# A change to a kernel

A Trainium2 kernel in raw Bass. Each change is traced through the code before it is run; then its result is given, and at the end why.

## The inputs

From the reference program:

~~~python
D_MODEL = 1024
BATCH = 1
SEQ = 512
DEPTH = 2
BLOCK = 128
A_WIDTH = D_MODEL // 2
A_HEAD_DIM = 64
A_HEADS = A_WIDTH // A_HEAD_DIM
A_KV_HEADS = A_HEADS // 4
WINDOW = 128
B_WIDTH = D_MODEL - A_WIDTH
SSM_GROUP = 16
SSM_GROUPS = B_WIDTH // SSM_GROUP
SSM_STATE = 64
DT_MIN = 0.001
DT_MAX = 0.1
C_WIDTH = D_MODEL
C_HEADS = A_HEADS
C_HEAD_DIM = C_WIDTH // C_HEADS
C_KV_HEADS = C_HEADS // 4
IDX_HEADS = 8
IDX_DIM = 64
TOPK_MAX = 256
NUM_BUCKETS = 32
REL_MAX_DIST = 1024
EPS = 1e-6
NEG_INF = -1e30
EVEN_SPLITS = (A_WIDTH, A_KV_HEADS * A_HEAD_DIM, A_KV_HEADS * A_HEAD_DIM, A_WIDTH, B_WIDTH, B_WIDTH)
ODD_SPLITS = (C_WIDTH, C_KV_HEADS * C_HEAD_DIM, C_KV_HEADS * C_HEAD_DIM, C_WIDTH,
              IDX_HEADS * IDX_DIM, IDX_DIM, IDX_HEADS)
N_EVEN = (DEPTH + 1) // 2
N_ODD = DEPTH // 2
HEAD_DIM = 64
N_HEADS_TOTAL = D_MODEL // HEAD_DIM
N_MEM_HEADS = 4
N_MIX_HEADS = N_HEADS_TOTAL - N_MEM_HEADS
D_MIX = N_MIX_HEADS * HEAD_DIM
MEM_TOKENS = 256
D_FF = 2816
def setup_inputs(seed=0):
    out = dict(first_inputs(seed))
    for name, value in second_inputs(seed + 1).items():
        if name != "x":
            out[name + "_2"] = value
    return out
def setup_inputs(seed=0):
    import zlib
    import numpy as np
    out = dict(_drawn_inputs(seed))
    spreads = {}
    factors = {'norm_g': 3.103,
     'ev_q_norm_g': 8.0,
     'ev_k_norm_g': 8.0,
     'ev_sinks': 4.864,
     'ev_ssm_log_dt': 3.827,
     'ev_ssm_a_re': 200.0,
     'ev_ssm_a_im': 3.757,
     'ev_ssm_b_re': 4.757,
     'ev_ssm_b_im': 4.728,
     'ev_ssm_c_re': 4.676,
     'ev_ssm_c_im': 4.864,
     'ev_glu_b': 8.0,
     'od_q_norm_g': 8.0,
     'od_k_norm_g': 8.0,
     'norm_mem_2': 4.65,
     'conv_b_2': 18.815,
     'norm_ffn_2': 3.645,
     'b_forget_2': 54.024}
    for name, (base, spread) in spreads.items():
        noise = np.random.default_rng([zlib.crc32(name.encode()), seed]).standard_normal(out[name].shape)
        drawn = base * np.exp(spread * noise) if base else spread * noise
        out[name] = __import__('jax').numpy.asarray(drawn.astype(out[name].dtype))
    for name, factor in factors.items():
        out[name] = (out[name] * factor).astype(out[name].dtype)
    return out
~~~

## The kernel

This version passes the check below. Parts that the changes do not touch are left out, as marked.

~~~python
import math
from contextlib import ExitStack
import numpy as np
import concourse.bass as bass
from concourse import mybir
F32 = mybir.dt.float32
F32R = mybir.dt.float32r
BF16 = mybir.dt.bfloat16
I32 = mybir.dt.int32
ALU = mybir.AluOpType
ACT = mybir.ActivationFunctionType
P = 128
S = 512
T = S // P
# ... lines 15 to 18 left out
BIG = 3e38
MAGIC = 12582912.0
AH, AD, AKV = 8, 64, 2
CH, CD, CKV = 8, 128, 2
IH, ID = 8, 64
# ... lines 24 to 26 left out
FH, FD = 12, 64
LO = 96
# ... lines 29 to 33 left out
C_NORM_G, C_MIX, C_MEM, C_FFN, C_GLU, C_SKIP, C_EQ, C_EK, C_OQ, C_OK = 0, 16, 32, 48, 64, 72, 76, 77, 78, 79
# ... lines 35 to 41 left out
    def at(self, n):
        return self.base + n
# ... lines 44 to 48 left out
    def at(self, n):
        return self.base + n
class Weights:
# ... lines 52 to 78 left out
    def split(self, pool, until):
        for n in range(self.cut, min(len(self.slots), until + SPLIT)):
            kk, nn, _ = self.slots[n]
# ... lines 82 to 94 left out
    def parts(self, n):
        kk, nn, _ = self.slots[n]
        view = lambda t: t[:, n % SPLIT, 0:kk * nn].rearrange("p (k n) -> p k n", k=kk)
        return view(self.hi), view(self.lo)
def block_kernel(nc, t, out):
    ctx = ExitStack()
    with ctx:
# ... lines 102 to 120 left out
        AW, CW, FW = AH * AD, CH * CD, FH * FD
# ... lines 122 to 151 left out
        w_mem_k, w_mem_v, w_q, w_k, w_v, w_qm, w_out = ([0, 0] for _ in range(7))
# ... lines 153 to 158 left out
        for layer in range(2):
# ... lines 160 to 166 left out
            w_qm[layer] = wide(w_in, 3 * FW + (FH if layer == 0 else 0), 256)
# ... lines 168 to 190 left out
        ps = ctx.enter_context(nc.psum_tensor("ps", [P, 8, 512], F32))
# ... lines 192 to 254 left out
        class Seam:
# ... lines 256 to 302 left out
            def scalar(self, act):
                link = linker(act, act_link)
                normed = self.normed
                def scaled(tile):
# ... lines 307 to 313 left out
                    act.activation(seam_stat[:, 1, tile:tile + 1], seam_stat[:, 0, tile:tile + 1], ACT.Sqrt, scale=1.0 / D,
                                   bias=eps_col[:, 0:1]).then_inc(self.rooted.s, 1)
                    act.wait_ge(self.inverted.s, self.inverted.at(tile + 1))
                    act.activation(normed[:, tile % 2, :], h[:, tile, :], ACT.Copy,
                                   scale=seam_stat[:, 2, tile:tile + 1]).then_inc(self.scaled.s, 1)
                def hi(half):
                    for k in range(4, KD):
                        act.wait_ge(self.turned.s, self.turned.at(4 * half + k // 2 + 1))
                        act.activation(self.x(x_hi, k, half), self.bank(k), ACT.Copy,
                                       scale=col[:, self.gain + k:self.gain + k + 1]).then_inc(self.hi_ready.s, 1)
# ... lines 324 to 365 left out
        class EvenLayer:
# ... lines 367 to 369 left out
            def __init__(self):
# ... lines 371 to 400 left out
                self.L, self.PT = place("a_L", 76, [P, 4, 2 * P]), place("a_PT", 80, [P, 2, 7 * P])
# ... lines 402 to 416 left out
                self.inv_ready, self.spread, self.spread_free, self.scored, self.logged, self.expd = (
                    sem("a_" + n) for n in ("inv_ready", "spread", "spread_free", "scored", "logged", "expd"))
# ... lines 419 to 474 left out
            def load_more(self, sp):
# ... lines 476 to 478 left out
                sp.dma_start(neg_sink[:, :], t["ev_sinks"].to_broadcast([P, AH])).then_inc(self.sink_in, 16)
# ... lines 480 to 482 left out
            def tensor(self, pe):
# ... lines 484 to 532 left out
                def outputs(k):
# ... lines 534 to 540 left out
                    for d in range(self.Q):
                        for b in range(4):
                            r = slice(32 * b, 32 * b + 32)
                            pe.matmul(ps[r, y, d * P:S], self.tm[r, k, d, :], self.u[r, k, 0:S - d * P], start=d == 0, stop=False,
                                      skip_group_check=True)
                    pe.wait_ge(self.X_ready, k + 1)
                    for s in range(self.Q):
                        for part in range(2):
                            for b in range(4):
                                c0 = 128 * k + 32 * b
                                mm = pe.matmul(ps[32 * b:32 * b + 32, y, s * P + 1:(s + 1) * P], self.ca[:, s + 1, part, c0:c0 + 32],
                                               self.X[k][part][:, b * P:b * P + P - 1], start=False, stop=s == 3 and part == 1,
                                               skip_group_check=True)
# ... lines 554 to 562 left out
                def spread(i):
# ... lines 564 to 567 left out
                    for tile in range(T):
                        for e in range(2):
                            c = 12 * tile + 2 * i + e
                            mm = pe.matmul(ps[64 * e:64 * e + 64, 2 + 4 * (i % 2), tile * P:(tile + 1) * P],
                                           self.inv[:, c:c + 1].to_broadcast([P, 64]), ident[:, :], start=True, stop=True)
# ... lines 573 to 616 left out
            def keys(self, qb):
                return max(qb - 1, 0), qb + 1
            def attend(self, pe):
                def scores(s):
                    pair, qb = self.steps[s]
                    k0, k1 = self.keys(qb)
# ... lines 623 to 627 left out
                    for e in range(2):
                        r = slice(64 * e, 64 * e + 64)
                        pe.matmul(ps[:, e, 0:(k1 - k0) * P], self.q[r, pair, qb * P:(qb + 1) * P], self.k[r, pair // 2, k0 * P:k1 * P],
                                  start=True, stop=True).then_inc(self.scored, 1)
                def turn(s):
                    _, qb = self.steps[s]
                    k0, k1 = self.keys(qb)
# ... lines 635 to 638 left out
                    for e in range(2):
                        pe.wait_ge(self.scaled, 2 * s + e + 1)
                        for i in range(k1 - k0):
                            c0 = e * (k1 - k0) * P + i * P
                            mm = pe.transpose(ps[:, 2 + 2 * (s % 2), c0:c0 + P], self.L[:, (2 * s + e) % 4, i * P:(i + 1) * P], ident[:, :])
                    mm.then_inc(self.turned, 1)
                def values(pair):
# ... lines 646 to 649 left out
                    for kb in range(T):
                        n = P if kb == T - 1 else 2 * P
                        for e in range(2):
                            mm = pe.matmul(ps[64 * e:64 * e + 64, 3, kb * P:kb * P + n], self.v[:, kb, kv * AD:(kv + 1) * AD],
                                           self.PT[:, e, 2 * kb * P:2 * kb * P + n], start=kb == 0, stop=kb == T - 1, skip_group_check=True)
# ... lines 655 to 714 left out
            def scalar(self, act):
# ... lines 716 to 730 left out
                def tables(k):
                    act.wait_ge(self.turns_ready, k + 1)
                    act.activation(self.cs[:, 1, k, :], self.cs[:, 0, k, :], ACT.Sin, scale=6.283185)
                    link(act.activation(self.cs[:, 0, k, :], self.cs[:, 0, k, :], ACT.Abs))
                    act.activation(self.cs[:, 0, k, :], self.cs[:, 0, k, :], ACT.Sin, scale=-6.283185,
                                   bias=pih_col[:, 0:1]).then_inc(self.table_ready, 1)
# ... lines 737 to 753 left out
                act.activation(self.R[:, 12, :], self.R[:, 11, :], ACT.Sin, scale=6.283185)
                act.activation(self.R[:, 13, :], self.R[:, 11, :], ACT.Sin, scale=3.1415925).then_inc(self.sin_ready, 1)
# ... lines 756 to 799 left out
                act.activation(self.inv[:, :], ps[:, 6, 0:T * 12], ACT.Sqrt, bias=eps_col[:, 0:1]).then_inc(self.root_ready, 1)
# ... lines 801 to 820 left out
            def soft(self, act):
                def probs(s):
                    pair, qb = self.steps[s]
                    k0, k1 = self.keys(qb)
                    w = (k1 - k0) * P
                    for e in range(2):
                        hd = 2 * pair + e
                        x, y = self.stat[:, (2 * s + e) % 4, :], self.L[:, (2 * s + e) % 4, 0:w]
                        act.wait_ge(self.logged, 2 * s + e + 1)
                        act.activation(x[:, 3:4], neg_sink[:, hd:hd + 1], ACT.Exp, scale=-1.0, bias=x[:, 0:1])
                        act.activation(y, y, ACT.Exp, scale=-1.0, bias=x[:, 0:1], accum_out=x[:, 1:2]).then_inc(self.expd, 1)
                def copy(s):
                    pair, qb = self.steps[s]
                    k0, k1 = self.keys(qb)
# ... lines 835 to 848 left out
                def glu(n):
# ... lines 850 to 855 left out
                    act.activation(dst[:, i, :], ps[:, 7 - 2 * (n % 2), :], ACT.Identity,
                                   bias=col[:, C_GLU + n:C_GLU + n + 1]).then_inc(self.glu_ready, 1)
# ... lines 858 to 876 left out
            def vector(self, dve):
# ... lines 878 to 946 left out
                def times(dst, src, re, im, sign):
                    by_h = lambda x: x.unsqueeze(1).unsqueeze(3).to_broadcast([P, 2, ST, GH])
# ... lines 949 to 964 left out
                for k in range(4):
                    w = self.cs[:, 0, k, :]
                    by_j = lambda x: x.rearrange("p (b c) -> p b c", b=4)
                    link(dve.tensor_tensor(by_j(w), self.time[:, :].unsqueeze(1).to_broadcast([P, 4, self.C]),
                                           par[:, 1, 4 * k:4 * k + 4].unsqueeze(2).to_broadcast([P, 4, self.C]), ALU.mult))
# ... lines 970 to 979 left out
                def chunk_states(k):
# ... lines 981 to 997 left out
                    for src, dst in ((t0, e0), (t2, e1)):
                        for b in range(4):
                            j = 4 * k + b
                            ins = dve.tensor_tensor_scan(by_j(dst)[:, b, :], par[:, 6, j:j + 1].to_broadcast([P, self.C]), by_j(src)[:, b, :],
# ... lines 1002 to 1039 left out
            def weigh(self, dve):
                link = linker(dve, dve_link)
                def logits(s):
                    pair, qb = self.steps[s]
                    k0, k1 = self.keys(qb)
# ... lines 1045 to 1047 left out
                    for e in range(2):
                        hd, u = 2 * pair + e, (2 * s + e) % 4
                        if s >= 2:
                            dve.wait_ge(self.turned, s - 1)
                        dve.wait_ge(self.scored, 2 * s + e + 1)
                        dve.tensor_tensor_reduce(out=self.L[:, u, 0:w], in0=ps[:, e, 0:w], in1=self.window[:, hd, w - 1::-1],
                                                 scale=-AD ** -0.5, scalar=neg_sink[:, hd:hd + 1], op0=ALU.add, op1=ALU.min,
                                                 accum_out=self.stat[:, u, 0:1]).then_inc(self.logged, 1)
                def scaled(s):
                    pair, qb = self.steps[s]
                    k0, k1 = self.keys(qb)
# ... lines 1059 to 1064 left out
                    for e in range(2):
                        dve.tensor_scalar(self.L[:, u + e, 0:w], self.L[:, u + e, 0:w], x[:, e, 2:3], None, ALU.mult).then_inc(self.scaled, 1)
# ... lines 1067 to 1114 left out
        def at_a(name, kb, shape, dt=F32):
            return nc.alloc_sbuf_tensor_at(name, shape, dt, offset=arena_at + int(kb * KB))
        def at(name, kb, shape, dt=F32):
            return at_a(name, 10 + kb, shape, dt)
        class OddLayer:
# ... lines 1120 to 1129 left out
            def __init__(self, seam, out_):
# ... lines 1131 to 1141 left out
                self.L, self.PT = place("od_L", 82, [P, 4, S]), place("od_PT", 56, [P, 28 * P])
# ... lines 1143 to 1150 left out
                self.scored, self.logged, self.expd, self.scaled = (sem("o_" + n) for n in ("scored", "logged", "expd", "scaled"))
# ... lines 1152 to 1164 left out
                self.steps = [(hd, qb) for hd in range(CH) for qb in range(T)]
                quarters = [(self.gate_unit + 4 + i // 4, 2 * (i % 4)) for i in range(16)]
                self.fill = {}
                for hd, at_ in enumerate(self.FILL):
                    for qb in at_:
                        self.fill[T * hd + qb] = quarters.pop(0)
# ... lines 1171 to 1177 left out
            def sync(self, sp):
# ... lines 1179 to 1181 left out
                for hd in range(CH):
                    if hd == 0:
                        sp.wait_ge(self.evacuated, 4)
                    if hd >= 2:
                        sp.wait_ge(self.logged, T * (hd - 1))
                    sp.dma_start(self.far[:, hd % 2, :], bass.AP(bias_rows, hd * BX + 1, [[1, P], [1, S]])).then_inc(self.far_in[hd % 2], 16)
                    if hd % 2 == 1:
                        W.load(sp, w_od_gate + hd // 2)
            def tensor(self, pe):
# ... lines 1191 to 1227 left out
                def spread(i):
# ... lines 1229 to 1233 left out
                    pe.matmul(ps[:, 4 + i % 4, :], ident[:, i:i + 1].to_broadcast([P, P]), self.inv[:, :],
# ... lines 1235 to 1263 left out
            def attend(self, pe):
                def scores(u):
                    hd, qb = self.steps[u]
# ... lines 1267 to 1272 left out
                    mm = pe.matmul(ps[:, u % 3, 0:w], self.qk[:, 2 + hd, qb * P:(qb + 1) * P], self.qk[:, hd // 4, 0:w],
# ... lines 1274 to 1276 left out
                    mm.then_inc(self.scored, 1)
                def turn(u):
                    _, qb = self.steps[u]
# ... lines 1280 to 1282 left out
                    for i in range(qb + 1):
                        mm = pe.transpose(ps[:, 4 + u % 2, i * P:(i + 1) * P], self.L[:, u % 4, i * P:(i + 1) * P], ident[:, :])
                    mm.then_inc(self.turned, 1)
                def values(hd):
                    pe.wait_ge(self.copied, T * (hd + 1))
                    if hd >= 1:
                        pe.wait_ge(self.freed, hd)
                    kv = hd // 4
                    for kb in range(T):
                        c0 = (13 * (hd % 2) + 4 * kb) * P
                        mm = pe.matmul(ps[:, 6, kb * P:S], self.v[:, kb, kv * CD:(kv + 1) * CD], self.PT[:, c0:c0 + S - kb * P],
                                       start=kb == 0, stop=kb == T - 1, skip_group_check=True)
# ... lines 1295 to 1299 left out
                for u in range(n):
                    hd, qb = self.steps[u]
# ... lines 1302 to 1313 left out
                    if qb == 0 and hd > 0:
                        values(hd - 1)
# ... lines 1316 to 1326 left out
            def scalar(self, act):
# ... lines 1328 to 1341 left out
                def seen(n):
                    qb, _ = self.pairs[n]
# ... lines 1344 to 1354 left out
                keys = done(self.ki_unit)
                act.activation(self.ki[0:ID, :], keys[0:ID, :], ACT.Copy)
                act.activation(self.ki[ID:2 * ID, :], keys[0:ID, :], ACT.Copy)
                act.activation(self.raw_wi[ID:ID + IH, :], keys[ID:ID + IH, :], ACT.Copy).then_inc(self.evacuated, 1)
                act.wait_ge(self.wi_turned, 1)
                act.activation(self.wi[:, :, :], ps[:, 3, 0:T * IH].rearrange("p (t c) -> p t c", t=T), ACT.Copy,
                               scale=(IH * ID) ** -0.5).then_inc(self.wi_ready, 1)
# ... lines 1362 to 1373 left out
                act.activation(self.inv[0:10, :], ps[0:10, 3, :], ACT.Sqrt, bias=eps_col[0:10, 0:1]).then_inc(self.root_ready, 1)
# ... lines 1375 to 1379 left out
            def soft(self, act):
                def probs(u):
                    _, qb = self.steps[u]
                    w = (qb + 1) * P
                    x, y = self.stat[:, u % 4, :], self.L[:, u % 4, 0:w]
                    act.wait_ge(self.logged, u + 1)
                    act.activation(y, y, ACT.Exp, scale=-1.0, bias=x[:, 0:1], accum_out=x[:, 1:2]).then_inc(self.expd, 1)
                def copy(u):
                    hd, qb = self.steps[u]
                    if hd >= 2 and qb == 0:
                        act.wait_ge(self.summed, hd - 1)
                    act.wait_ge(self.turned, u + 1)
                    c0 = (13 * (hd % 2) + qb) * P
# ... lines 1393 to 1410 left out
            def vector(self, dve):
# ... lines 1412 to 1426 left out
                def best(qb):
                    work = self.scores_of(qb)
                    link(dve.max(self.top[:, :], work))
                    link(dve.match_replace(out=work, in_to_replace=self.top[:, :], in_values=work, imm_value=-BIG))
# ... lines 1431 to 1434 left out
                def rank(n):
                    for _ in range(n):
# ... lines 1437 to 1454 left out
            def weigh(self, dve):
                link = linker(dve, dve_link)
                def logits(u):
                    hd, qb = self.steps[u]
# ... lines 1459 to 1461 left out
                    dve.wait_ge(self.scored, u + 1)
                    if qb == 0:
                        dve.wait_ge(self.far_in[hd % 2], 16 * (hd // 2 + 1))
                    dve.tensor_tensor_reduce(out=self.L[:, u % 4, 0:w], in0=ps[:, u % 3, 0:w], in1=self.far[:, hd % 2, w - 1::-1],
                                             scale=-CD ** -0.5, scalar=BIG, op0=ALU.add, op1=ALU.min,
                                             accum_out=self.stat[:, u % 4, 0:1]).then_inc(self.logged, 1)
                def scaled(u):
                    _, qb = self.steps[u]
# ... lines 1470 to 1473 left out
                    dve.tensor_scalar(self.L[:, u % 4, 0:w], self.L[:, u % 4, 0:w], x[:, 2:3], None, ALU.mult).then_inc(self.scaled, 1)
                def finish(hd):
                    dve.wait_ge(self.summed, hd + 1)
                    if hd >= 4:
                        dve.wait_ge(self.gated, 4)
                    g = self.gate[:, hd, :]
                    hi, lo = self.operand(hd)
# ... lines 1481 to 1501 left out
        vm = [at_a(f"vm{l}", 4 + 4 * l, [P, 2, MH * FD]) for l in range(2)]
        normed = at("normed", 48, [P, 2, D])
        class Memory:
# ... lines 1505 to 1520 left out
            def scalar(self, act):
                link = linker(act, act_link)
                for i in range(2):
                    act.wait_ge(self.arrived[i], 16)
                    link(act.activation(normed[:, i, :], self.tiles[:, i, :], ACT.Square, accum_out=seam_stat[:, 0, i:i + 1]))
                    act.activation(seam_stat[:, 1, i:i + 1], seam_stat[:, 0, i:i + 1], ACT.Sqrt, scale=1.0 / D,
                                   bias=eps_col[:, 0:1]).then_inc(self.rooted, 1)
                    act.wait_ge(self.inverted, i + 1)
                    act.activation(self.tiles[:, i, :], self.tiles[:, i, :], ACT.Copy,
                                   scale=seam_stat[:, 2, i:i + 1]).then_inc(self.scaled, 1)
                for k in range(4, KD):
                    act.wait_ge(self.turned, k // 2 + 1)
                    act.activation(self.hi[0][:, k, :], self.bank(k), ACT.Copy, scale=self.gain(0, k)).then_inc(self.hi_ready, 1)
# ... lines 1534 to 1584 left out
        class Mixer:
            SEQ = (0, 1, "m0", "m1", 2, 3, 4, 5)
            N = 8 * T
            def __init__(self, layer):
                self.layer = layer
                name = f"mix{layer}_"
                q_, k_ = (at(name + n, kb, [P, 6, S]) for n, kb in (("q", 0), ("k", 12)))
                self.q, self.k = q_, k_
                self.v = at(name + "v", 24, [P, T, FH * FD])
                self.qm = at(name + "qm", 36, [P, 2, S])
                self.o_hi, self.o_lo = at(name + "o_hi", 0, [P, 6, S], F32R), at(name + "o_lo", 12, [P, 6, S], F32R)
                self.m_hi, self.m_lo = at(name + "m_hi", 36, [P, 2, S], F32R), at(name + "m_lo", 40, [P, 2, S], F32R)
                self.PT = at(name + "PT", 48, [P, 2, T, S])
                self.L = at(name + "L", 64, [P, 4, S])
                self.stat = at(name + "stat", 78.75, [P, 4, 4])
                if layer == 0:
                    self.c32, self.cum = at("cum32", 44, [LO + FH, S]), at("cum", 72, [LO + FH, S], F32R)
                    self.fz, self.fa = at("forget_logit", 74, [FH, S]), at("forget_soft", 76, [FH, S])
                    self.sel32, self.sel = at("sel32", 78, [LO + FH, FH]), at("sel", 78.25, [LO + FH, FH], F32R)
                    self.b_f = at("b_f", 78.5, [FH, 1])
                    self.tables_in, self.soft_ready, self.cum_ready = sem("forget_in"), sem("forget_soft"), sem("cum_ready")
                else:
                    self.tmp, self.mask = at("rope_tmp", 44, [P, 2, S]), at("dilated_mask", 72, [P, S])
                    self.cos, self.sin = at("rope_cos", 74, [P, S]), at("rope_sin", 76, [P, S])
                    self.tables_in, self.swapped, self.swap_free, self.roped = (sem(n) for n in ("rope_in", "swapped", "swap_free", "roped"))
                n = 2 * self.N
                self.scored, self.logged, self.expd, self.scaled = (tally("mix_" + x, n) for x in ("scored", "logits", "probs", "scaled"))
                self.turned, self.copied = tally("mix_turned", n), tally("mix_copied", n)
                self.summed, self.freed = tally("mix_values", 16), tally("mix_freed", 8)
                wq, wk, wv, wqm = w_q[layer], w_k[layer], w_v[layer], w_qm[layer]
                b = []
                for slot, dst, bank in ((wq[0], q_, 4), (wk[0], k_, 6)):
                    for j in range(2):
                        b.append((slot, "turned", j, bank + j, dst[:, j, :]))
                if layer == 0:
                    b.append((w_forget, "forget", 0, 0, None))
                for tile in range(T):
                    b.append((wv[0], "tokens", tile, 1 + tile, self.v[:, tile, 0:256]))
                self.prelude = len(b)
                self.first_v = self.prelude - T
                def turned(slot, dst, j0):
                    for j in range(2):
                        b.append((slot, "turned", j, 6 + j, dst[:, j0 + j, :]))
                def tokens(slot, i):
                    for tile in range(T):
                        b.append((slot, "tokens", tile, 6 + tile % 2, self.v[:, tile, 256 * i:256 * i + 256]))
                turned(wqm, self.qm, 0)
                turned(wq[1], q_, 2)
                turned(wk[1], k_, 2)
                tokens(wv[1], 1)
                turned(wq[2], q_, 4)
                turned(wk[2], k_, 4)
                tokens(wv[2], 2)
                self.blocks = b
                self.evacuated = tally("mix_evacuated", len(b))
                last_of = [m == len(b) - 1 or b[m + 1][0] != b[m][0] for m in range(len(b))]
                self.ends = last_of
                self.told = [sum(not e for e in last_of[4:m + 1]) for m in range(len(b))]
                self.block_done = tally("mix_block", self.told[-1])
                self.made = {}
                for m, (slot, kind, j, _, _) in enumerate(b):
                    self.made[slot, j] = m
                self.fill = []
                for m in range(self.prelude, len(b)):
                    if b[m][1] == "tokens":
                        self.fill.append((m, 0, KD))
                    else:
                        self.fill += [(m, 0, KD // 2), (m, KD // 2, KD)]
                self.steps = [(i, p, qb) for i, p in enumerate(self.SEQ) for qb in range(T)]
                self.swaps, self.turned_by_act = {}, {}
                self.rope_tiles = []
                if layer == 1:
                    for i in range(2):
                        self.rope_tiles += [(q_, i, self.made[wq[0], i]), (k_, i, self.made[wk[0], i])]
                    for i in (1, 2):
                        for dst, w in ((q_, wq), (k_, wk)):
                            for j in range(2):
                                m = self.made[w[i], j]
                                step = [f[0] for f in self.fill].index(m) + 1
                                self.swaps[step] = len(self.rope_tiles)
                                self.turned_by_act[m] = len(self.rope_tiles)
                                self.rope_tiles.append((dst, 2 * i + j, m))
                def operand(k):
                    if k < 6:
                        return self.o_hi[:, k, :], self.o_lo[:, k, :]
                    return self.m_hi[:, k - 6, :], self.m_lo[:, k - 6, :]
                w = w_out[layer]
                self.out = Out([[w, w + 1], [w + 2, w + 3]], out_groups, operand, [(6, 7, 0, 1), (2, 3, 4, 5)],
# ... lines 1673 to 1678 stand in the diff
                    j = int(p[1])
                    c = 128 * j + 64 * e
                    return self.qm[r, j, :], km[self.layer][r, j, :], lambda kb: vm[self.layer][:, kb, c:c + 64]
                c = 128 * p + 64 * e
                return self.q[r, p, :], self.k[r, p, :], lambda kb: self.v[:, kb, c:c + 64]
            def sync(self, sp):
                if self.layer == 0:
                    sp.dma_start(self.b_f[:, :], t["b_forget_2"].rearrange("a h -> h a")).then_inc(self.tables_in, 16)
                    sp.dma_start(self.sel32[:, :], t["c_sel_twice"]).then_inc(self.tables_in, 16)
                else:
                    for dst, src in ((self.cos, "c_rope_cos"), (self.sin, "c_rope_sin"), (self.mask, "c_dilated")):
                        sp.dma_start(dst[:, :], t[src]).then_inc(self.tables_in, 16)
            def dense(self, pe, m, k0, k1):
                slot, kind, j, bank, _ = self.blocks[m]
                if k0 == 0:
                    if j == 0:
                        pe.wait_ge(W.split_done, slot + 1)
                    before = [i for i in range(m) if self.blocks[i][3] == bank]
                    if before:
                        pe.wait_ge(self.evacuated.s, self.evacuated.at(before[-1] + 1))
                hi, lo = W.parts(slot)
                for k in range(k0, k1):
                    if kind == "tokens":
                        mm = product(pe, ps[:, bank, 0:256], [v[:, k, :] for v in (hi, lo)], [v[:, k, j * P:(j + 1) * P] for v in xs],
                                     k == 0, k == KD - 1, True)
                    else:
                        mm = product(pe, ps[:, bank, :], [v[:, k, j * P:(j + 1) * P] for v in (hi, lo)], [v[:, k, :] for v in xs],
                                     k == 0, k == KD - 1, False)
                if k1 == KD:
                    mm.then_inc(W.used if self.ends[m] else self.block_done.s, 1)
            def tensor(self, pe):
# ... lines 1710 to 1715 stand in the diff
                            pe.wait_ge(self.evacuated.s, self.evacuated.at(self.made[w_qm[layer], j] + 1))
                            pe.wait_ge(memory.evacuated, 4 * layer + 4)
                        elif layer == 0:
                            pe.wait_ge(self.evacuated.s, self.evacuated.at(self.made[w_k[layer][p // 2], p % 2] + 1))
                        else:
                            place = [(id(d), tile) for d, tile, _ in self.rope_tiles].index((id(self.k), p))
                            pe.wait_ge(self.roped, place + 1)
                    if s == 0:
                        pe.wait_ge(self.evacuated.s, self.evacuated.at(self.first_v + 1))
                        if layer == 0:
                            pe.wait_ge(self.cum_ready, 1)
# ... lines 1727 to 1743 stand in the diff
                        pe.wait_ge(self.evacuated.s, self.evacuated.at(self.first_v + 3))
                    for e in range(2):
                        pe.wait_ge(self.scaled.s, self.scaled.at(2 * s + e + 1))
                        if s >= 1:
                            pe.wait_ge(self.copied.s, self.copied.at(2 * (s - 1) + e + 1))
                        for i in range(self.keys(p, qb)):
                            mm = pe.transpose(ps[:, 2 + e, i * P:(i + 1) * P], self.L[:, (2 * s + e) % 4, i * P:(i + 1) * P], ident[:, :])
                        mm.then_inc(self.turned.s, 1)
                def values(i):
                    p = self.SEQ[i]
                    mem = isinstance(p, str)
                    if not mem:
                        pe.wait_ge(self.evacuated.s, self.evacuated.at(self.made[w_v[layer][p // 2], T - 1] + 1))
                    pe.wait_ge(self.copied.s, self.copied.at(2 * T * (i + 1)))
                    if i >= 1:
                        pe.wait_ge(self.freed.s, self.freed.at(i))
                    kt = 2 if mem else T
                    for kb in range(kt):
                        a = 0 if mem else kb * P
                        for e in range(2):
                            mm = pe.matmul(ps[64 * e:64 * e + 64, 4, a:S], self.head(p, e)[2](kb), self.PT[:, e, kb, a:S],
                                           start=kb == 0, stop=kb == kt - 1, skip_group_check=True)
                            if kb == kt - 1:
                                mm.then_inc(self.summed.s, 1)
                for m in range(4, self.prelude):
                    self.dense(pe, m, 0, KD)
                if layer == 0:
                    self.dense(pe, *self.fill[0])
                scores(0)
                if layer == 1:
                    self.dense(pe, *self.fill[0])
                for s in range(self.N):
                    if s + 1 < self.N:
                        scores(s + 1)
                    if s + 1 < len(self.fill):
                        self.dense(pe, *self.fill[s + 1])
                    elif s == self.N - 5:
                        pe.wait_ge(W.split_done, out_.slots[0][0] + 1)
                        pe.wait_ge(self.freed.s, self.freed.at(6))
                        pe.wait_ge(self.evacuated.s, self.evacuated.at(len(self.blocks) - 1))
                        out_.part(pe, 0, 0, 0, (0, 1))
                    elif s == self.N - 4:
                        out_.part(pe, 0, 0, 0, (2, 3))
                    elif s == self.N - 3:
                        pe.wait_ge(self.evacuated.s, self.evacuated.at(len(self.blocks)))
                        out_.part(pe, 0, 0, 1, (0, 1))
                    elif s == self.N - 2:
                        out_.part(pe, 0, 0, 1, (2, 3))
                    elif s == self.N - 1:
                        pe.wait_ge(self.logged.s, self.logged.at(2 * self.N))
                        out_.part(pe, 0, 0, 2)
                    if s % T == 0 and s > 0:
                        values(s // T - 1)
                    turn(s)
                out_.part(pe, 0, 0, 3).then_inc(W.used, 1)
                values(7)
                pe.wait_ge(W.split_done, out_.slots[0][1] + 1)
                pe.wait_ge(self.freed.s, self.freed.at(7))
                for tile in range(T):
                    out_.part(pe, 0, 1, tile, (4, 6, 7))
                pe.wait_ge(self.freed.s, self.freed.at(8))
                for tile in range(T):
                    out_.part(pe, 0, 1, tile, (5,)).then_inc(out_.summed.s if tile < T - 1 else W.used, 1)
            def scalar(self, act):
                link = linker(act, act_link)
                def swap(i, x):
                    if i >= 1:
                        act.wait_ge(self.swap_free, i)
                    for q in range(4):
                        ins = act.activation(ps[32 * q:32 * q + 32, 5, :], x[32 * (q ^ 1):32 * (q ^ 1) + 32, :], ACT.Copy,
                                             scale=1.0 if q % 2 else -1.0)
                    ins.then_inc(self.swapped, 1)
                def evacuate(m):
                    slot, kind, j, bank, dst = self.blocks[m]
                    if m < 4:
                        act.wait_ge(W.used, slot + 1)
                    elif self.ends[m]:
                        act.wait_ge(W.used, slot + 1)
                    else:
                        act.wait_ge(self.block_done.s, self.block_done.at(self.told[m]))
                    if kind == "forget":
                        act.wait_ge(self.tables_in, 32)
                        act.activation(self.fz[:, :], ps[0:FH, bank, :], ACT.Identity, bias=self.b_f[:, 0:1]).then_inc(self.evacuated.s, 1)
                        act.wait_ge(self.evacuated.s, self.evacuated.at(m + 1))
                        link(act.activation(self.fa[:, :], self.fz[:, :], ACT.Abs))
                        link(act.activation(self.fa[:, :], self.fa[:, :], ACT.Exp, scale=-1.0))
                        act.activation(self.fa[:, :], self.fa[:, :], ACT.Ln, bias=1.0).then_inc(self.soft_ready, 1)
                    else:
                        if m in self.turned_by_act:
                            swap(self.turned_by_act[m], ps[:, bank, :])
                        act.activation(dst, ps[:, bank, 0:dst.shape[1]], ACT.Copy).then_inc(self.evacuated.s, 1)
                def probs(s):
                    _, p, qb = self.steps[s]
                    w = self.keys(p, qb) * P
                    for e in range(2):
                        u = (2 * s + e) % 4
                        act.wait_ge(self.logged.s, self.logged.at(2 * s + e + 1))
                        act.activation(self.L[:, u, 0:w], self.L[:, u, 0:w], ACT.Exp, scale=-1.0, bias=self.stat[:, u, 0:1],
                                       accum_out=self.stat[:, u, 1:2]).then_inc(self.expd.s, 1)
                def copy(s):
                    i, p, qb = self.steps[s]
                    n = self.keys(p, qb)
                    if i >= 1 and qb == 0:
                        act.wait_ge(self.summed.s, self.summed.at(2 * i))
                    for e in range(2):
                        act.wait_ge(self.turned.s, self.turned.at(2 * s + e + 1))
                        act.activation(self.PT[:, e, 0:n, qb * P:(qb + 1) * P],
                                       ps[:, 2 + e, 0:n * P].rearrange("p (k q) -> p k q", q=P), ACT.Copy).then_inc(self.copied.s, 1)
                for m in range(self.prelude):
                    evacuate(m)
                    if self.layer == 1 and 1 <= m < 5:
                        dst, tile, made = self.rope_tiles[m - 1]
                        act.wait_ge(self.evacuated.s, self.evacuated.at(max(made, 1) + 1))
                        swap(m - 1, dst[:, tile, :])
                probs(0)
                for s in range(self.N):
                    if s + 1 < self.N:
                        probs(s + 1)
                    if s + 1 < len(self.fill) and self.fill[s + 1][2] == KD:
                        evacuate(self.fill[s + 1][0])
                    copy(s)
            def vector(self, dve):
                link, layer = linker(dve, dve_link), self.layer
                def logits(s):
                    _, p, qb = self.steps[s]
                    w = self.keys(p, qb) * P
                    if isinstance(p, str):
                        bias = causal[:, 0:w]
                    elif layer == 0:
                        bias = by_x(causal, qb, w)
                    else:
                        bias = by_x(self.mask, qb, w)
                    for e in range(2):
                        u = (2 * s + e) % 4
# ... lines 1878 to 1884 stand in the diff
                    w = self.keys(p, qb) * P
                    for e in range(2):
                        u = (2 * s + e) % 4
                        dve.wait_ge(self.expd.s, self.expd.at(2 * s + e + 1))
                        link(dve.reciprocal(self.stat[:, u, 2:3], self.stat[:, u, 1:2]))
                        dve.tensor_scalar(self.L[:, u, 0:w], self.L[:, u, 0:w], self.stat[:, u, 2:3], None, ALU.mult).then_inc(self.scaled.s, 1)
                def finish(i):
                    p = self.SEQ[i]
                    dve.wait_ge(self.summed.s, self.summed.at(2 * (i + 1)))
                    hi, lo = self.out.operand(6 + int(p[1]) if isinstance(p, str) else p)
                    link(dve.tensor_copy(hi, ps[:, 4, :]))
                    dve.tensor_tensor(lo, ps[:, 4, :], hi.bitcast(F32), ALU.subtract).then_inc(self.freed.s, 1)
                def rope(i):
                    dst, tile, m = self.rope_tiles[i]
                    x, tmp = dst[:, tile, :], self.tmp[:, i % 2, :]
                    dve.wait_ge(self.swapped, i + 1)
                    dve.wait_ge(self.evacuated.s, self.evacuated.at(m + 1))
                    dve.tensor_tensor(tmp, ps[:, 5, :], self.sin[:, :], ALU.mult).then_inc(self.swap_free, 1)
                    link(dve.tensor_tensor(x, x, self.cos[:, :], ALU.mult))
                    dve.wait_ge(self.swap_free, i + 1)
                    dve.tensor_tensor(x, x, tmp, ALU.add).then_inc(self.roped, 1)
                if layer == 0:
                    fz, fa, cum, c32 = self.fz, self.fa, self.cum, self.c32
                    dve.wait_ge(self.tables_in, 32)
                    dve.tensor_copy(self.sel[:, :], self.sel32[:, :])
                    link(dve.memset(c32[:, :], 0.0))
                    link(dve.tensor_copy(cum[:, :], c32[:, :]))
                    dve.wait_ge(self.soft_ready, 1)
                    link(dve.scalar_tensor_tensor(fz[:, :], fz[:, :], 0.0, fa[:, :], ALU.min, ALU.subtract))
                    link(dve.memset(fa[:, :], 1.0))
                    link(dve.tensor_tensor_scan(c32[0:FH, :], fa[:, :], fz[:, :], 0.0, ALU.mult, ALU.add))
                    link(dve.tensor_scalar(c32[0:FH, :], c32[0:FH, :], -FD ** 0.5, None, ALU.mult))
                    link(dve.tensor_copy(cum[0:FH, :], c32[0:FH, :]))
                    dve.tensor_tensor(cum[LO:LO + FH, :], c32[0:FH, :], cum[0:FH, :].bitcast(F32), ALU.subtract).then_inc(self.cum_ready, 1)
                else:
                    dve.wait_ge(self.tables_in, 48)
                    for i in range(4):
                        rope(i)
                logits(0)
                for s in range(self.N):
                    scaled(s)
                    if s + 1 < self.N:
                        logits(s + 1)
                    if s in self.swaps:
                        rope(self.swaps[s])
                    if s % T == 1 and s > T:
                        finish(s // T - 1)
                finish(7)
                for tile in range(T):
                    self.out.add(dve, 0, tile)
        class ConvFFN:
            def __init__(self, layer):
                self.layer = layer
                name = f"ffn{layer}_"
                a_hi, a_lo = at(name + "a_hi", 0, [P, HALF, S], F32R), at(name + "a_lo", 22, [P, HALF, S], F32R)
                self.a_hi, self.a_lo = a_hi, a_lo
                self.cv = at(name + "cv", 56, [P, 4, 2, S])
                self.base_ready = tally("ffn_base", 4 * HALF)
                self.conv_done, self.silu_done, self.joined, self.freed = (
                    tally("ffn_" + n, 2 * HALF) for n in ("conv", "silu", "joined", "freed"))
                self.out = []
                for part in range(2):
                    w = w_down[layer, part]
                    self.out.append(Out([[w, w + 1, w + 2], [w + 3, w + 4, w + 5]], down_groups,
                                        lambda k: (a_hi[:, k, :], a_lo[:, k, :]), [(0, 1, 2, 3), (4, 5, 6, 7)]))
                self.units = [(part, i) for part in range(2) for i in range(HALF)]
            def up_bank(self, i, half):
                return (2 * i + 2 + half) % 8
            def up_slot(self, u):
                return w_up[self.layer, u // HALF] + u % HALF
            def tap(self, j, half, u):
                return col[:, C_CONV + 176 * self.layer + 44 * j + FC * half + u:][:, 0:1]
            def up(self, pe, u):
                part, i = self.units[u]
                slot = self.up_slot(u)
                pe.wait_ge(W.split_done, slot + 1)
# ... lines 1961 to 1990 left out
            def scalar(self, act):
                cv = self.cv
                def base(u):
# ... lines 1994 to 1996 left out
                    for half in range(2):
                        act.activation(cv[:, u % 4, half, :], ps[:, self.up_bank(u % HALF, half), :], ACT.Identity,
                                       scale=self.tap(2, half, u), bias=self.tap(3, half, u)).then_inc(self.base_ready.s, 1)
# ... lines 2000 to 2008 left out
            def vector(self, dve):
# ... lines 2010 to 2022 left out
                def join(u):
                    _, i = self.units[u]
# ... lines 2025 to 2040 left out
        class Final:
# ... lines 2042 to 2045 left out
            def load(self, sp):
                sp.wait_ge(self.gain_free.s, self.gain_free.at(2 * Mixer.N))
                src = t["norm_final_2"].rearrange("(a d) -> a d", a=1).to_broadcast([P, D])
# ... lines 2049 to 2062 left out
            def scalar(self, act):
                link = linker(act, act_link)
                link(act.activation(seam_stat[:, 0, 0:1], eps_col[:, 0:1], ACT.Sqrt))
                for tile in range(T):
                    act.wait_ge(self.out.added.s, self.out.added.at(4 + tile + 1))
                    link(act.activation(self.res[:, tile, :], h[:, tile, :], ACT.Square, accum_out=seam_stat[:, 0, tile:tile + 1]))
                    act.activation(seam_stat[:, 1, tile:tile + 1], seam_stat[:, 0, tile:tile + 1], ACT.Sqrt, scale=1.0 / D,
                                   bias=eps_col[:, 0:1]).then_inc(self.rooted, 1)
# ... lines 2071 to 2090 left out
        with stage() as b:
            @b.sync
            def _(sp):
# ... lines 2094 to 2102 left out
                sp.wait_ge(mixers[0].scored.s, mixers[0].scored.at(2 * Mixer.N))
# ... lines 2104 to 2109 left out
            def _(pool):
# ... lines 2111 to 2113 left out
            def _(pe):
# ... lines 2115 to 2126 left out
            def _(act):
# ... lines 2128 to 2139 left out
            def _(dve):
# ... lines 2141 to 2153 left out
def constants():
# ... lines 2155 to 2168 left out
    dilated = np.where(count > 0, np.log(np.maximum(count, 1)) * math.sqrt(FD), NEG).astype(f)
# ... lines 2170 to 2175 left out
    sel_twice = np.zeros((LO + FH, FH), f)
    sel_twice[0:FH] = sel_twice[LO:LO + FH] = np.eye(FH, dtype=f)
# ... lines 2178 to 2210 left out
~~~

## The check

Each version is built for the chip and then run in the instruction-level simulator with its race detector on. The run must end, and the outputs must be finite and agree with the reference within bounds. A version can fail by a data race, a semaphore race, a deadlock, NaN or inf, wrong values, a read of memory that it has not written, or a refusal by the build. The simulator fills memory that was never written with NaN and refuses most reads of bytes that still belong to an earlier tile.

## Change 1, to the kernel above

~~~diff
--- before.py
+++ after.py
@@ -1673,6 +1673,10 @@
                                [0, 1, 2, 3, 4, 6, 7, 5])
             def keys(self, p, qb):
                 return 2 if isinstance(p, str) else qb + 1
+            def column(self, p, qb):
+                if isinstance(p, str):
+                    return 2 * P * (qb % 2)
+                return P if qb == 1 else 0
             def head(self, p, e):
                 r = slice(64 * e, 64 * e + 64)
                 if isinstance(p, str):
@@ -1710,6 +1714,8 @@
                 layer, out_ = self.layer, self.out
                 def scores(s):
                     i, p, qb = self.steps[s]
+                    if self.column(p, qb):
+                        return
                     if qb == 0:
                         if isinstance(p, str):
                             j = int(p[1])
@@ -1727,17 +1733,21 @@
                     else:
                         pe.wait_ge(self.logged.s, self.logged.at(2 * s))
                     decay = layer == 0 and not isinstance(p, str)
-                    w = self.keys(p, qb) * P
-                    for e in range(2):
-                        q_, k_, _ = self.head(p, e)
-                        mm = pe.matmul(ps[:, e, 0:w], q_[:, qb * P:(qb + 1) * P], k_[:, 0:w], start=True, stop=not decay)
-                        if not decay:
-                            mm.then_inc(self.scored.s, 1)
-                    if decay:
+                    blocks = (qb, qb + 1) if qb < T - 1 and self.column(p, qb + 1) else (qb,)
+                    for b in blocks:
+                        c, w = self.column(p, b), self.keys(p, b) * P
+                        for e in range(2):
+                            q_, k_, _ = self.head(p, e)
+                            mm = pe.matmul(ps[:, e, c:c + w], q_[:, b * P:(b + 1) * P], k_[:, 0:w], start=True, stop=not decay,
+                                           skip_group_check=True)
+                            if not decay:
+                                mm.then_inc(self.scored.s, 1)
+                    for b in blocks if decay else ():
+                        c, w = self.column(p, b), self.keys(p, b) * P
                         for e in range(2):
                             hd = 2 * p + e
-                            pe.matmul(ps[:, e, 0:w], self.sel[:, hd:hd + 1].to_broadcast([LO + FH, P]), self.cum[:, 0:w],
-                                      start=False, stop=True).then_inc(self.scored.s, 1)
+                            pe.matmul(ps[:, e, c:c + w], self.sel[:, hd:hd + 1].to_broadcast([LO + FH, P]), self.cum[:, 0:w],
+                                      start=False, stop=True, skip_group_check=True).then_inc(self.scored.s, 1)
                 def turn(s):
                     _, p, qb = self.steps[s]
                     if s == 0:
@@ -1878,7 +1888,8 @@
                         if s >= 2:
                             dve.wait_ge(self.turned.s, self.turned.at(2 * (s - 2) + e + 1))
                         dve.wait_ge(self.scored.s, self.scored.at(2 * s + e + 1))
-                        dve.tensor_tensor_reduce(out=self.L[:, u, 0:w], in0=ps[:, e, 0:w], in1=bias, scale=-FD ** -0.5, scalar=BIG,
+                        c = self.column(p, qb)
+                        dve.tensor_tensor_reduce(out=self.L[:, u, 0:w], in0=ps[:, e, c:c + w], in1=bias, scale=-FD ** -0.5, scalar=BIG,
                                                  op0=ALU.add, op1=ALU.min, accum_out=self.stat[:, u, 0:1]).then_inc(self.logged.s, 1)
                 def scaled(s):
                     _, p, qb = self.steps[s]
~~~

### Trace

1. The diff, hunk by hunk.
 - Hunk 1 adds `column(p, qb)`. It returns 0 or 256 for memory heads by qb parity, 128 for a token head at qb 1, and 0 otherwise.
 - Hunk 2 makes `scores(s)` return at once when its column is nonzero.
 - Hunk 3 makes each `scores` call whose next block has a nonzero column write two query blocks into PSUM banks 0 and 1 (`ps[:, e, c:c + w]`). All q·k matmuls come first, then all decay matmuls. `scored` is incremented 4 times per paired call, and `skip_group_check=True` is added.
 - Hunk 4 makes `logits` read `ps[:, e, c:c + w]`.

2. Shapes and columns.
 - Token head, qb 0: c=0, w=128. For qb 1: c=128, w=256, ending at 384. qb 2 has c=0, w=384 and qb 3 has c=0, w=512, each issued alone.
 - Memory head: w=256, with c=0 and 256 for the pairs (0,1) and (2,3), ending at 512.
 - Every piece stays inside one 2 KiB bank of 512 fp32. The DVE input still has width w, and `self.L` and the bias are unchanged. The operands are legal.

3. Semaphore counts. Does `scored` still reach its values in the order `logits` expects?
 - Step 0 (p=0, qb 0, layer 0) gives blocks (0,1). The decay loop increments for b0e0, b0e1, b1e0, b1e1, making 1, 2, 3, 4.
 - `logits(0)` waits for 1 and 2, and `logits(1)` waits for 3 and 4.
 - Step 2 adds 5 and 6, and step 3 adds 7 and 8.
 - Middle step 8 (p="m0", qb 0) gives 17 to 20, and step 10 gives 21 to 24.
 - Last step 31 (p=5, qb 3) gives 63 and 64, which equals `2 * self.N`. The totals match the tally.

4. The waits that go with the skipped calls. A skipped call drops only `pe.wait_ge(self.logged.s, self.logged.at(2 * s))` for an odd s, since the other waits stand under `qb == 0` or `s == 0`. Does a later overwrite lose its guard?
 - `scores(2)` waits for logged 4, which covers both readers of banks 0 and 1 from steps 0 and 1.
 - `scores(4)` waits for 8, and `scores(10)` waits for 20. Reuse by the next call stays ordered.
 - The output part at s=31 still waits for logged 64.

5. Deadlock. `scores(1)` issues nothing and PE goes on to `turn(0)`, which needs `scaled` 1 and 2. Those need logged 1 and 2, hence scored 1 and 2, already issued in `scores(0)`. `scores(2)` at s=1 needs logged 4. DVE gives it after `scaled(0)`, with `logits(1)` requiring scored 3 and 4 only. At that point `logits(1)` has s < 2 and no `turned` wait. For a middle case, `scores(10)` is called at s=9 and needs logged 20, given by `logits(9)`. That one waits for `turned` at 2*7+e+1, issued by `turn(7)` earlier on PE. No cycle arises.

6. Within a pair, does anything hold PE's second block away from DVE's read of the first? Layer 0, s=0, decay loop:
 - `pe.matmul(ps[:, e, c:c + w], self.sel[...], ..., start=False, stop=True, ...).then_inc(self.scored.s, 1)`.
 - b=0, e=0 writes bank 0 columns 0:128 and makes scored 1.
 - b=0, e=1 writes bank 1 and makes scored 2.
 - b=1, e=0 writes bank 0 columns 128:384, with no PE wait before it.
 - DVE, once scored is 1, runs `tensor_tensor_reduce` with `in0=ps[:, 0, 0:128]`, which is bank 0 on all four quadrants.

 Nothing orders that DVE read with the b=1 write into bank 0. Between the first increment and that write lies only one other 128-column matmul. Bank 1 has the same pair: b=1, e=1 against `logits(0)` for e=1, which waits for scored 2. The Trainium skill's page "PSUM — Partial Sum Buffer" says that a TensorE write and a VectorE read in one bank and quadrant collide even at disjoint columns, and that the guard must be per bank, not per address. The old code kept this rule, because every next write to banks 0 and 1 followed `logged.at(2 * s)`. The fault stands.

7. Memory heads, s=8: the q·k matmul for b=0, e=0 increments `scored` to 17. The q·k matmul for b=1, e=0 then writes bank 0 columns 256:512 while `logits(8)` may read columns 0:256. The same conflict appears, in both layers. Token heads of layer 1 have it too, since `decay` is false there.

8. Accumulation bits in layer 0, a separate question: do the b=0 decay matmuls still add onto q·k? Bank 0 at s=0 sees this sequence:
 - q·k b=0 with `start=True` on columns 0:128 sets those bits.
 - q·k b=1 with `start=True` on columns 128:384 clears the bits of the whole bank, then sets only 128:384.
 - decay b=0 with `start=False` on 0:128 finds clear bits and overwrites.
 - decay b=1 on 128:384 finds set bits and adds.

 The same PSUM page states that a second opening matmul in a bank and quadrant clears the first group's bits, so the first group's next matmul overwrites its partial sum. For query block 0 of all 12 layer 0 token heads, q·k is thus lost and the logits hold only the decay. The values are finite. `skip_group_check=True` leaves the bits as they are. Query block 1 is right.

9. Do the non-decay pairs suffer from the bits? Each is a single `start=True` matmul with nothing added later, and clearing bits leaves data alone. Their values are unharmed.

10. NaN or unwritten memory: every column that `logits` reads is written by its block's q·k matmul, at the same `column` and `keys`. For s=9, PE writes 256:512 and DVE reads 256:512. Nothing unwritten is read.

11. Weighing. Two faults stand. The lost q·k sum in step 8 is certain, but would show only when outputs are compared. The unordered PE write and DVE read of one bank in step 6 exists from the first step of the first mixer, with no semaphore path on any schedule, and the race detector meets it during the run, before any comparison. The remaining doubt is whether the conflict is judged by bank or by byte; by byte, the columns are disjoint and wrong values would be what shows. The forecast is a data race on PSUM bank 0, with wrong values behind it.

Verdict before the run: it fails with a data race (chance of passing: 3 in 100).

### Result

The version failed with a data race.

~~~text
PsumBankConflict: PSUM bank conflict (core 0): DVE READ(ps) and the earlier PE WRITE(ps) both use PSUM bank 0, partitions 0-31, and nothing orders them: the earlier instruction is PE instruction #3161 and engine DVE is only synchronized with PE instructions through #3159.
Prior Instruction I-5666 :  PE Matmult out=[dt.float32@ps_set+128:[[4096, 128], [1, 256]]] in=[dt.float32r@cum_141_set:[[512, 108], [1, 256]], dt.float32r@sel_145_set:[[12, 108], [0, 128]]] start_tensor_calc=False stop_tensor_calc=True tile_size=(128, 128) tile_position=(0, 0)  update:S[mix_scored]++1
Current Instruction I-15335 : DVE TENSOR_TENSOR_REDUCE_ADD_MIN wait:S[mix_scored]>=1 out=[dt.float32@mix0_L_138_set:[[2048, 128], [1, 128]], dt.float32@mix0_stat_139_set:[[16, 128], [1, 1]]] in=[dt.float32@ps_set:[[4096, 128], [1, 128]], dt.float32@causal_118_set+384:[[512, 128], [1, 128]], 300000000000000000000000000000000000000, -0.125] isa_opcode=174 verify=True op_name=TENSOR_TENSOR_REDUCE_ADD_MIN rd1_en=True subdim=0 shape=CustomDveShape.TTSS imm2=0.0 row=1 perf_max=0 stateful=False 
~~~

## Trying a fix

Step 6 found this: PE #3161, I-5666, is its b=1, e=0 decay write at `ps+128`, 256 wide. I-15335 is `logits(0)`, whose `mix_scored>=1` covers PE only through #3159. Each paired read needs its bank's second block counted; step 8's bit clearing needs mending too.

~~~diff
--- before.py
+++ after.py
@@ -1743,7 +1743,5 @@
                             if not decay:
                                 mm.then_inc(self.scored.s, 1)
-                    for b in blocks if decay else ():
-                        c, w = self.column(p, b), self.keys(p, b) * P
-                        for e in range(2):
+                        for e in range(2) if decay else ():
                             hd = 2 * p + e
                             pe.matmul(ps[:, e, c:c + w], self.sel[:, hd:hd + 1].to_broadcast([LO + FH, P]), self.cum[:, 0:w],
@@ -1888,5 +1886,6 @@
                         if s >= 2:
                             dve.wait_ge(self.turned.s, self.turned.at(2 * (s - 2) + e + 1))
-                        dve.wait_ge(self.scored.s, self.scored.at(2 * s + e + 1))
+                        ahead = 2 if qb < T - 1 and self.column(p, qb + 1) else 0
+                        dve.wait_ge(self.scored.s, self.scored.at(2 * s + ahead + e + 1))
                         c = self.column(p, qb)
                         dve.tensor_tensor_reduce(out=self.L[:, u, 0:w], in0=ps[:, e, c:c + w], in1=bias, scale=-FD ** -0.5, scalar=BIG,
~~~

The first read of a pair now waits for `2 * s + e + 3`, reached by the second block's last write to bank `e`; all four increments come from one `scores` call, so no cycle arises. Each decay now follows its own q·k before the next opening matmul clears the bits. Totals stay at 64. The remaining risk is an ordering in left-out lines that leaned on the dropped odd-step waits, which looks small. Chance of passing: 90 in 100.

The patched version passed the check.

The run confirms that no bank conflict remains and that the values stay within bounds; the patched version was not run on a chip. The patch cures the fault: the longer wait gives up only the overlap of a pair's first reads with its second block. The regrouped decay gives up the "all q·k first" order. Its need rests on the page's rule. The risk named in left-out lines did not show.

## Why change 1 failed

The deciding rule is in the message and in the Trainium skill's page "PSUM — Partial Sum Buffer": two engines are kept apart by bank and quadrant, so disjoint columns give no protection. Before the change, one block lay in each bank, and the next write waited for `logged`. A chip is exposed as well: the page describes an error status and mostly wrong data for colliding readers when the accesses overlap.

The trace in hindsight. The forecast was right. Step 6 decided it, and the result settles the doubt left in step 11: the checker judges by bank, not by byte. Recounted, `scored` 1 to 4, 17 to 20 and 63 to 64 hold.

Step 8 follows the page's rule of clearing a whole bank. No run shown tests it: the failing version stopped at the conflict before any comparison, and the patched version closes each decay group before the next `start=True`.

To carry over. When several matmul pieces are packed into one PSUM bank and quadrant, order every read by another engine against every write there, not only against the write of its own columns. Either the reader waits for the later write, as in the patch, or the later write waits for the reader. Check also that no other group's `start=True` in the same bank and quadrant falls between an open group's first matmul and its accumulating one.
